# A change to a kernel

A Trainium2 kernel in raw Bass. Each change is traced through the code before it is run; then its result is given, and at the end why.

## The inputs

From the reference program:

~~~python
D_MODEL = 2048
BATCH = 1
SEQ = 256
DEPTH = 2
N_META = 16
N_A = DEPTH // 2
N_B = DEPTH - N_A
HG_KDIM = 128
HG_HEADS = D_MODEL // HG_KDIM
HG_FDIM = HG_HEADS * HG_KDIM
HG_VDIM = D_MODEL // HG_HEADS
CHUNK = 64
FOX_HEADS = 16
FOX_HDIM = D_MODEL // FOX_HEADS
Q_BLOCK = 128
EPS = 1e-6
MASK_VALUE = -1e30
DEPTH_2 = 1
HYENA_WIDTH = 1024
HYENA_ORDER = 2
HYENA_EMB = 33
HYENA_FILTER_HIDDEN = 64
HYENA_FAST_DECAY = 0.3
HYENA_SLOW_DECAY = 1.5
HYENA_TARGET = 1e-2
MLSTM_WIDTH = 1024
MLSTM_HEADS = 4
MLSTM_HEAD_DIM = MLSTM_WIDTH // MLSTM_HEADS
MLSTM_CHUNK = 128
N_MLSTM_GATES = 4 * MLSTM_HEADS
SHORT_CONV = 3
SHORT_CONV_CH = 3 * HYENA_WIDTH + 2 * MLSTM_WIDTH
IN_COLS = SHORT_CONV_CH + 2 * MLSTM_WIDTH + N_MLSTM_GATES + 2 * D_MODEL
FFN_HIDDEN = -(-8 * D_MODEL // (3 * 256)) * 256
RMS_EPS = 1e-6
_drawn_inputs = setup_inputs
def setup_inputs(seed=0):
    out = dict(first_inputs(seed))
    for name, value in second_inputs(seed + 1).items():
        if name != "x":
            out[name + "_2"] = value
    return out
def setup_inputs(seed=0):
    import zlib
    import numpy as np
    out = dict(_drawn_inputs(seed))
    spreads = {}
    factors = {'gamma_lb': 6.844,
     'a_norm': 3.129,
     'a_out_norm': 4.174,
     'kv_norm': 8.0,
     'fox_b_f': 4.451,
     'fox_k_norm': 8.0,
     'b_norm': 8.0,
     'b_q_norm': 8.0,
     'filt_freq1_2': 30.072,
     'filt_freq2_2': 30.968,
     'norm1_w_2': 8.0,
     'w_in_2': 3.483,
     'conv_w_2': 3.466,
     'conv_b_2': 64.0,
     'filt_w1_2': 3.624,
     'filt_b1_2': 4.386,
     'filt_w2_2': 3.616,
     'filt_b2_2': 8.0,
     'filt_w3_2': 3.584,
     'hyena_bias_2': 5.976,
     'mlstm_gate_bias_2': 64.0,
     'w_branch_a_2': 3.52,
     'w_branch_b_2': 64.0,
     'w_out_2': 3.473,
     'norm2_w_2': 64.0,
     'w_gate_up_2': 33.992,
     'w_down_2': 34.008}
    for name, (base, spread) in spreads.items():
        noise = np.random.default_rng([zlib.crc32(name.encode()), seed]).standard_normal(out[name].shape)
        drawn = base * np.exp(spread * noise) if base else spread * noise
        out[name] = jnp.asarray(drawn.astype(out[name].dtype))
    for name, factor in factors.items():
        out[name] = (out[name] * factor).astype(out[name].dtype)
    return out
~~~

## The kernel

This version passes the check below. Parts that the changes do not touch are left out, as marked.

~~~python
from contextlib import ExitStack
import numpy as np
import concourse.bass as bass
from concourse import mybir
F32 = mybir.dt.float32
F32R = mybir.dt.float32r
U32 = mybir.dt.uint32
ALU = mybir.AluOpType
ACT = mybir.ActivationFunctionType
X = mybir.AxisListType.X
P = 128
D = 2048
NT = D // P
META, SEQ = 16, 256
T = META + SEQ
# ... lines 16 to 30 left out
for _name, _w in (("a_norm", NT), ("a_out_norm", NT), ("kv_norm", NT), ("k_norm", NT), ("b_norm", NT),
# ... lines 32 to 42 left out
class Product:
# ... lines 44 to 52 left out
    def first(self, gg, c):
        return self.c0 + gg * self.k_chunks + c
    def slot(self, gg, c):
        return self.first(gg, c) % RING
    def index(self, p, gg, c):
        return p * (2 * self.k_chunks) + self.first(gg, c)
    def landings(self, p, gg, c):
        return p * (2 * self.k_chunks // RING) + (self.first(gg, c) // RING + 1)
# ... lines 61 to 66 left out
def layout():
    Product.chunks, Product.uses = 0, [0, 0]
    p = {}
    p["a_in"] = Product(8, 8, 0, T)
    p["a_out"] = Product(2, 8, 0, T)
# ... lines 72 to 83 left out
def program(nc, stream, h_in, params, consts, masks_a, mask_fox, mask_ml, dft, windows, z_pos, w1, w2, w3, out):
    prod = layout()
    n_chunks = Product.chunks
    assert n_chunks % RING == 0 and tuple(stream.shape) == (n_chunks, P, CHUNK)
    pieces = {"a_in": 4, "a_out": 4, "kv": 4, "b_in": 4, "b_out": HEADS, "w2": 4, "branches": 4, "out2": 4,
              "gate_up": 4}
    piece0, x_split = {}, {}
    total = 0
    for name, n in pieces.items():
        piece0[name], total = total, total + n
        x_split[name] = total
    with ExitStack() as ctx:
        sems = {}
        def S(name):
            if name not in sems:
                sems[name] = ctx.enter_context(nc.semaphore(name))
            return sems[name]
# ... lines 101 to 113 left out
        ones = cst[:, 128:256]
        PS = ctx.enter_context(nc.psum_tensor("PS", [P, 8, 512], F32))
# ... lines 116 to 143 left out
        XH = sb(ctx, "XH", [P, NT, T], F32R)
        XL = sb(ctx, "XL", [P, NT, T], F32R)
        with ExitStack() as ph:
            AQ = sb(ph, "AQ", [P, NT, T])
            AF = sb(ph, "AF", [P, NT, T])
            AV = sb(ph, "AV", [P, NT, T])
            AZ = sb(ph, "AZ", [P, NT, T])
            AB = sb(ph, "AB", [P, NT, T])
# ... lines 152 to 203 left out
        for name in ("a_in", "a_out", "kv", "b_in", "w2", "out2", "gate_up"):
            prod[name].x_ready = piece0[name]
        prod["br_b"].x_ready = piece0["branches"]
        prod["br_a"].x_ready = piece0["branches"] + 2
        prod["b_in"].full_rms = True
        sums_after = [prod["a_in"], prod["kv"], prod["w2"], prod["gate_up"], prod["down"]]
        sum_bank = (7, 7, 7, 7, 3)
# ... lines 211 to 218 left out
        def follow(eng, q, chunk, before, parts, mid=lambda: None, at=2, early={}):
            def group(p, gg, then):
                for c in range(q.k_chunks):
                    if then is before and c in early:
                        early[c]()
                    chunk(q, p, gg, c)
                    if c == (at if then is before else 2):
                        then()
            then, p0 = before, 0
            for pairs, after in parts:
                group(p0, 0, then)
                if p0 == 0:
                    mid()
                group(p0, 1, lambda: after(p0, 0))
                if pairs == 2:
                    group(p0 + 1, 0, lambda: after(p0, 1))
                    group(p0 + 1, 1, lambda: after(p0 + 1, 0))
                elif pairs > 2:
                    with eng.Fori(p0 + 1, p0 + pairs) as p:
                        group(p, 0, lambda: after(p - 1, 1))
                        group(p, 1, lambda: after(p, 0))
                p0 += pairs
                then = (lambda last, do: lambda: do(last, 1))(p0 - 1, after)
            return then
        @block.sync
        def _(sp):
# ... lines 245 to 248 left out
            for q in range(4):
                sp.dma_start(H[:, 4 * q:4 * q + 4, :], h_in[:, 4 * q:4 * q + 4, :]).then_inc(S(f"h_landed{q}"), 16)
                weights(q, slice(q, q + 1))
                if q == 1:
                    sp.dma_start(cst[:, :], consts).then_inc(S("consts_landed"), 16)
# ... lines 254 to 263 left out
        def _(gp):
            gp.dma_start(zp[:, :], z_pos).then_inc(S("mlp_landed"), 16)
            gp.dma_start(f_w[0:EMB, 0, :], w1).then_inc(S("mlp_landed"), 16)
            gp.dma_start(f_w[:, 1, :], w2).then_inc(S("mlp_landed"), 16)
            gp.dma_start(a_m[:, :, :], masks_a).then_inc(S("masks_a_landed"), 16)
            def fold_squares(i, scratch, n):
                for half in range(2):
                    gp.wait_ge(S("squares"), 4 * i + 2 * half + 2)
# ... lines 272 to 284 stand in the diff
                gp.tensor_tensor(w[:, 2, :], AF[:, h, :], w[:, 2, :], ALU.mult).then_inc(S("a_state_in"), 1)
                gp.tensor_tensor(w[:, 3, :], AQ[:, h, :], w[:, 3, :], ALU.mult).then_inc(S("a_state_in"), 1)
            fold_squares(1, AB, T)
            gp.wait_ge(S("xl_ready"), x_split["kv"])
            gp.dma_start(fox_m[:, :], mask_fox).then_inc(S("mask_fox_landed"), 16)
            gp.wait_ge(S("xl_ready"), x_split["w2"])
            gp.dma_start(ml_m[:, :, :, :], mask_ml).then_inc(S("mask_ml_landed"), 16)
            gp.dma_start(dftm[:, :, :, :], dft).then_inc(S("dft_landed"), 16)
            fold_squares(2, MG, SEQ)
            w3_halves = w3.rearrange("p (b h n) -> h p b n", h=2, n=512)
            gp.wait_ge(S("m_vt"), 4)
            gp.dma_start(w3_0[:, :, :], w3_halves[0]).then_inc(S("w3_landed0"), 16)
            gp.wait_ge(S("m_num"), 2 * MH)
            gp.dma_start(y_win[:, :, :, :], windows[:, :, :, 0:512]).then_inc(S("window_landed0"), 16)
            gp.wait_ge(S("m_out"), MH)
            gp.dma_start(w3_1[:, :, :], w3_halves[1]).then_inc(S("w3_landed1"), 16)
            gp.wait_ge(S("y_windowed"), 4 * 2)
            gp.dma_start(y_win[:, :, :, :], windows[:, :, :, 512:1024]).then_inc(S("window_landed1"), 16)
            fold_squares(3, g_scratch, SEQ)
        @block.scalar
        def _(act):
            n_self = [0]
            def own(ins, name=None, count=None):
                if name is None:
                    n_self[0] += 1
                name, count = name or "act_own", count or n_self[0]
                ins.then_inc(S(name), 1)
                act.wait_ge(S(name), count)
            def chunk(q, p, gg, c):
# ... lines 314 to 323 left out
            def through(q, dst, p_first, func, name):
                def after(p, gg):
                    act.wait_ge(bank_free[gg], p + (q.use0[gg] + 2))
                    t = dst[:, bass.ds((p - p_first) * 8 + 4 * gg, 4), 0:q.tokens]
                    act.activation(t, t, func).then_inc(S(name), 1)
                return after
            def nothing(p, gg):
                pass
            def squares(q, scratch, tok0, n):
                act.activation(scratch[:, 4 * q:4 * q + 4, 0:n], H[:, 4 * q:4 * q + 4, tok0:tok0 + n],
                               ACT.Square).then_inc(S("squares"), 1)
            def scaled_input(name, i, scratch, tok0, n):
# ... lines 336 to 340 left out
                if i[1] is not None:
                    for q in range(4):
                        act.wait_ge(S("xl_ready"), piece0[name] + q + 1)
                        squares(q, scratch, tok0, n)
            def rms(i, n):
                act.wait_ge(S("sum_ready"), i + 1)
                act.activation(small[:, 0, 0:n], PS[:, sum_bank[i], 0:n], ACT.Sqrt, bias=eps_t[:, :], scale=1.0 / D)\
                    .then_inc(S("rms_ready"), 1)
            def filter_sine(layer):
                act.wait_ge(S("f_arg"), layer + 1)
                act.activation(h2T[:, :] if layer else f_t[:, 3, :], f_t[:, 0, :], ACT.Sin)\
                    .then_inc(S("f_sin"), 1)
            def a_piece(k):
                def do():
# ... lines 355 to 375 stand in the diff
                    after(p, gg)
                    if gg == 0:
                        act.wait_ge(S("a_forget"), 4 * quarter + 4)
                        act.activation(AB[:, 4 * quarter:4 * quarter + 4, :], AF[:, 4 * quarter:4 * quarter + 4, :],
# ... lines 380 to 386 stand in the diff
                act.wait_ge(S("a_diff"), 4 * (h + 1))
                own(act.activation(w[:, 1, :], w[:, 0, :], ACT.Exp, scale=-1.0), "a_exp", 4 * h + 1)
                act.activation(w[:, 0, :], w[:, 0, :], ACT.Exp).then_inc(S("a_exp"), 1)
                act.activation(w[:, 2, :], w[:, 2, :], ACT.Exp).then_inc(S("a_exp"), 1)
                act.activation(w[:, 3, :], AB[:, h, :], ACT.Exp).then_inc(S("a_exp"), 1)
            def a_mix():
                tail()
                act.wait_ge(S("a_summed"), HEADS)
                act.activation(dec[:, :, :], AB[:, :, 15::64], ACT.Exp).then_inc(S("a_decay"), 1)
                a_exps(0)
                for i in range(HEADS + 2):
# ... lines 398 to 406 left out
                    if i >= 2:
# ... lines 408 to 410 left out
                            act.wait_ge(S("a_osum"), h - 1)
                        act.activation(a_SQ[h % 2][:, :], PS[:, 7, 0:T], ACT.Square).then_inc(S("a_oe"), 1)
                        act.activation(AQ[:, h, :], PS[:, 7, 0:T], ACT.Copy).then_inc(S("a_oe"), 1)
                act.wait_ge(S("a_osum"), HEADS)
                act.activation(a_rms[:, 0, :], PS[0:HEADS, 5, 0:T], ACT.Sqrt, bias=eps_t[0:HEADS, :], scale=1.0 / P)\
                    .then_inc(S("a_rms"), 1)
                for g in range(4):
# ... lines 418 to 424 stand in the diff
            def b_mid():
                act.wait_ge(S("f_abs"), 1)
                own(act.activation(F_row[:, 2, :], F_row[:, 1, :], ACT.Exp, scale=-1.0))
                act.activation(F_row[:, 3, :], F_row[:, 2, :], ACT.Ln, bias=ones[0:HEADS, 0:1]).then_inc(S("f_ln"), 1)
            q = prod["b_in"]
            tail_b = follow(act, q, chunk, lambda: scaled_input("b_in", (2, None), BN, META, SEQ),
                            [(2, nothing), (2, through(q, BZ, 2, ACT.Silu, "b_act"))], b_mid, at=1)
# ... lines 432 to 466 left out
            follow(act, prod["b_out"], chunk, b_mix, [(2, nothing)])
            q = prod["w2"]
            def silu_qk(p, gg):
                act.wait_ge(S("conv_step"), p * 24 + (12 * gg + 12))
                dst = QK[:, bass.ds((p - 3) * 8 + 4 * gg, 4), :]
                act.activation(dst, dst, ACT.Silu).then_inc(S("m_qk"), 1)
            tail_w2 = follow(act, q, chunk, lambda: scaled_input("w2", (3, 2), MG, META, SEQ),
                             [(3, nothing), (2, silu_qk), (1, nothing), (1, through(q, MO, 6, ACT.Sigmoid, "m_o")),
                              (4, through(q, MG, 7, ACT.Sigmoid, "merge_gates"))], lambda: rms(2, SEQ))
            mini(prod["gates"])
            def mixers():
# ... lines 478 to 485 left out
                act.activation(MR[:, :, 3, :], MR[:, :, 3, :], ACT.Ln, bias=ones[0:MH, 0:1]).then_inc(S("m_ln"), 1)
# ... lines 487 to 531 left out
            follow(act, prod["br_b"], chunk, mixers, [(2, nothing)], at=3, early={2: tail_w2})
# ... lines 533 to 540 left out
            follow(act, prod["br_a"], chunk, lambda: None, [(2, mixed_group)])
# ... lines 542 to 544 left out
            follow(act, prod["out2"], chunk, split_mixed, [(2, nothing)])
            q = prod["gate_up"]
            def gate_up(p, gg):
                if gg == 0:
                    act.wait_ge(bank_free[0], p + (q.use0[0] + 2))
                    act.activation(g_s[:, :, :], g_s[:, :, :], ACT.Silu).then_inc(S("g_silu"), 1)
# ... lines 551 to 553 left out
            tail_gu = follow(act, q, chunk, lambda: scaled_input("gate_up", (4, 3), g_scratch, META, SEQ),
                             [(11, gate_up)], lambda: rms(3, SEQ))
            def final_squares(p, gg):
                act.wait_ge(bank_free[gg], p + (prod["down"].use0[gg] + 2))
                squares(2 * p + gg, f_sq, META, SEQ)
            follow(act, prod["down"], chunk, tail_gu, [(2, final_squares)])()
            rms(4, SEQ)
        @block.vector
        def _(dve):
            n_self = [0]
            def own(ins, name=None, count=None):
                if name is None:
                    n_self[0] += 1
                name, count = name or "dve_own", count or n_self[0]
                ins.then_inc(S(name), 1)
                dve.wait_ge(S(name), count)
# ... lines 570 to 574 left out
            def chunk(q, p, gg, c):
# ... lines 576 to 587 left out
            def nothing(p, gg):
                pass
            def scaled(q, dst, p_first):
                def after(p, gg):
                    group_done(dve, q, p, gg)
                    rs = small[:, 1, T - q.tokens:T] if q.full_rms else small[:, 1, 0:q.tokens]
                    dve.tensor_tensor(dst[:, bass.ds((p - p_first) * 8 + 4 * gg, 4), 0:q.tokens],
                                      bank_group(gg, q.tokens), rs.unsqueeze(1).to_broadcast([P, GROUP, q.tokens]),
                                      ALU.mult).then_inc(bank_free[gg], 1)
                return after
# ... lines 598 to 601 left out
            def residual(q, gain, scratch, tok0, n):
                def after(p, gg):
                    group_done(dve, q, p, gg)
                    dst = H[:, p * 8 + 4 * gg:p * 8 + 4 * gg + 4, T - q.tokens:T]
                    dve.tensor_tensor(dst, dst, bank_group(gg, q.tokens), ALU.add).then_inc(bank_free[gg], 1)
                    dve.wait_ge(bank_free[gg], p + (q.use0[gg] + 2))
                    if (p, gg) != (1, 1):
                        gained(2 * p + gg, gain, scratch, tok0, n)
                return after
# ... lines 611 to 618 left out
            def lo_piece(name, k, src, n):
                dve.wait_ge(S("xh_ready"), piece0[name] + k + 1)
                dve.tensor_tensor(XL[:, 4 * k:4 * k + 4, 0:n], src, XH[:, 4 * k:4 * k + 4, 0:n].bitcast(F32),
                                  ALU.subtract).then_inc(S("xl_ready"), 1)
            def rms(i, n):
                dve.wait_ge(S("rms_ready"), i + 1)
# ... lines 625 to 632 left out
            def filter_argument(layer):
                dve.wait_ge(S("f_mm"), layer + 1)
                own(dve.tensor_scalar(f_t[:, 1, :], PS[rows, 6, 0:SEQ], pc(f"filt_b{layer + 1}", 0, rows),
                                      pc(f"filt_f{layer + 1}", 0, rows), ALU.add, ALU.mult))
                own(dve.tensor_scalar(f_t[:, 2, :], f_t[:, 1, :], 1 / (2 * np.pi), ROUND, ALU.mult, ALU.add))
                own(dve.tensor_scalar(f_t[:, 2, :], f_t[:, 2, :], -ROUND, None, ALU.add))
                for part in (TWO_PI_A, TWO_PI_B, TWO_PI_C):
                    own(dve.scalar_tensor_tensor(out=f_t[:, 1, :], in0=f_t[:, 2, :], scalar=-part, in1=f_t[:, 1, :],
                                                 op0=ALU.mult, op1=ALU.add))
                dve.tensor_scalar(f_t[:, 0, :], f_t[:, 1, :], PI_BELOW, -PI_BELOW, ALU.min, ALU.max)\
                    .then_inc(S("f_arg"), 1)
            q = prod["a_in"]
            def a_piece(k):
                def do():
                    dve.wait_ge(S(f"h_landed{k}"), 16)
# ... lines 648 to 657 stand in the diff
                dve.tensor_tensor(gam[:, 1, :], g0, gam[:, 0, :], ALU.subtract).then_inc(S("gam_diff"), 1)
                dve.tensor_tensor(gam[:, 2, :], g1, gam[:, 0, :], ALU.subtract).then_inc(S("gam_diff"), 1)
                dve.wait_ge(S("gam_exp"), 1)
                own(dve.tensor_tensor(gam[:, 0, :], gam[:, 3, :], gam[:, 4, :], ALU.add))
# ... lines 662 to 667 stand in the diff
                def after(p, gg):
                    evacuate(p, gg)
                    if gg == 0:
                        if quarter == 0:
                            dve.wait_ge(S("masks_a_landed"), 16)
                        dve.wait_ge(S("a_act"), 8)
                        for h in hs:
                            dve.tensor_scalar(AF[:, h, :], AF[:, h, :], gam[:, 6, h:h + 1], gam[:, 5, h:h + 1],
                                              ALU.mult, ALU.add).then_inc(S("a_forget"), 1)
                        dve.wait_ge(S("a_log"), quarter + 1)
                        dve.tensor_scalar(AF[:, 4 * quarter:4 * quarter + 4, :], AF[:, 4 * quarter:4 * quarter + 4, :],
                                          -1.0, 1.0, ALU.mult, ALU.add).then_inc(S("a_keys"), 1)
                        for h in hs:
# ... lines 681 to 689 stand in the diff
                    dve.wait_ge(S("a_o"), h - 3)
                chunks = AB[:, h, META:].rearrange("p (c t) -> p c t", c=4)
                middle = AB[:, h, META + 31::64].unsqueeze(2).to_broadcast([P, 4, 64])
                last = AB[:, h, META + 63::64].unsqueeze(2).to_broadcast([P, 4, 64])
                dve.tensor_tensor(w[:, 0, META:].rearrange("p (c t) -> p c t", c=4), chunks, middle, ALU.subtract)\
                    .then_inc(S("a_diff"), 1)
                dve.tensor_copy(w[:, 0, 0:META], AB[:, h, 0:META]).then_inc(S("a_diff"), 1)
                dve.tensor_tensor(w[:, 2, META:].rearrange("p (c t) -> p c t", c=4), last, chunks, ALU.subtract)\
                    .then_inc(S("a_diff"), 1)
                dve.tensor_tensor(w[:, 2, 0:META], AB[:, h, META - 1:META].to_broadcast([P, META]), AB[:, h, 0:META],
                                  ALU.subtract).then_inc(S("a_diff"), 1)
            def a_intra(h):
                w = W4[h % 4]
                dve.wait_ge(S("a_exp"), 4 * (h + 1))
                dve.tensor_tensor(w[:, 0, :], AQ[:, h, :], w[:, 0, :], ALU.mult).then_inc(S("a_intra"), 1)
                dve.tensor_tensor(w[:, 1, :], AF[:, h, :], w[:, 1, :], ALU.mult).then_inc(S("a_intra"), 1)
            def a_mix():
                tail()
                dve.wait_ge(S("a_summed"), HEADS)
                dve.wait_ge(chunk_used, prod["a_out"].c0 + RING)
# ... lines 710 to 715 left out
                for i in range(HEADS + 1):
# ... lines 717 to 734 left out
                    if i >= 1:
# ... lines 736 to 743 left out
                        for c in range(1, 4):
                            ins = dve.scalar_tensor_tensor(out=ss[:, c, :], in0=ss[:, c - 1, :], scalar=dec[:, h, c:c + 1],
                                                           in1=PS[:, 6, 128 * c:128 * c + 128], op0=ALU.mult,
                                                           op1=ALU.add)
# ... lines 748 to 752 left out
                dve.wait_ge(S("a_act"), 12)
                dve.reciprocal(a_rms[:, 1, :], a_rms[:, 0, :]).then_inc(S("a_rrms"), 1)
                for g in range(5):
                    if g < 4:
                        dve.wait_ge(S("a_spread"), g + 1)
                        for k in range(4):
                            h = 4 * g + k
                            own_last(dve.scalar_tensor_tensor(out=AQ[:, h, :], in0=AQ[:, h, :], scalar=pc("a_out_norm", h),
                                                              in1=PS[:, 4 * (g % 2) + k, 0:T], op0=ALU.mult, op1=ALU.mult))
                        own_wait()
                        dst = AQ[:, 4 * g:4 * g + 4, :]
                        dve.tensor_tensor(dst, dst, AZ[:, 4 * g:4 * g + 4, :], ALU.mult).then_inc(S("a_gated"), 1)
                    if g >= 1:
                        k = g - 1
# ... lines 767 to 773 stand in the diff
            def kv_mid():
                rms(1, T)
                for k in range(4):
                    gained(k, "b_norm", BN, META, SEQ)
            q = prod["kv"]
            tail_kv = follow(dve, q, chunk, kv_input, [(2, scaled(q, BK, 0)), (2, scaled(q, BV, 2))], kv_mid)
            mini(prod["fl"])
            q = prod["b_in"]
            def b_input():
# ... lines 783 to 787 left out
                own(dve.tensor_scalar(F_row[:, 0, :], F_row[:, 0, :], pc("b_f", 0, slice(0, HEADS)), None, ALU.add))
# ... lines 789 to 793 left out
            def b_mid():
# ... lines 795 to 797 left out
                own(dve.tensor_tensor_scan(F_row[:, 5, :], ones[0:HEADS, 0:1].to_broadcast([HEADS, T]), F_row[:, 4, :], 0.0,
                                           ALU.mult, ALU.add), "f_sum", 1)
# ... lines 800 to 804 left out
            tail_b = follow(dve, q, chunk, b_input, [(2, scaled(q, BQ, 0)), (2, scaled(q, BZ, 2))], b_mid, at=1)
            def b_logits(h):
# ... lines 807 to 812 left out
                for i, (a, b) in enumerate(((0, 144), (144, 416))):
                    dve.scalar_tensor_tensor(out=b_L[s][:, a:b], in0=PS[:, 2 + s, a:b],
                                             scalar=b_FQ[:, HEADS * i + h:HEADS * i + h + 1],
                                             in1=fox_m[:, a:b], op0=ALU.add, op1=ALU.add).then_inc(S("b_logit"), 1)
# ... lines 817 to 833 left out
            def b_mix():
# ... lines 835 to 845 left out
                for i in range(HEADS + 3):
# ... lines 847 to 863 left out
                    if i >= 3:
                        h = i - 3
                        dve.wait_ge(S("xh_ready"), piece0["b_out"] + h + 1)
                        dve.tensor_tensor(XL[:, h, 0:SEQ], b_Y[h % 3][:, :], XH[:, h, 0:SEQ].bitcast(F32),
                                          ALU.subtract).then_inc(S("xl_ready"), 1)
            tail_b = follow(dve, prod["b_out"], chunk, b_mix, [(2, residual(prod["b_out"], "norm1", MG, META, SEQ))])
            q = prod["w2"]
            def conv(dst_tiles, tile0):
                rest = MG[:, 2 * NT - GROUP:2 * NT, :]
                def after(p, gg):
                    group_done(dve, q, p, gg)
                    dve.tensor_tensor(rest, bank_group(gg, SEQ),
                                      small[:, 1, 0:SEQ].unsqueeze(1).to_broadcast([P, GROUP, SEQ]), ALU.mult)\
                        .then_inc(bank_free[gg], 1)
                    dve.wait_ge(bank_free[gg], p + (q.use0[gg] + 2))
                    def dst(j, a, b):
                        return dst_tiles[:, bass.ds(p * 8 + (4 * gg + j - tile0), 1), a:b].rearrange("p o t -> p (o t)")
                    def src(j, a, b):
                        return rest[:, j, a:b]
                    def col(name, j, k=0):
                        return par[:, bass.ds(p * 8 + (4 * gg + j + COLS[name] + 40 * k), 1)]
                    steps = p * 24 + 12 * gg
                    for j in range(GROUP):
                        dve.tensor_scalar(dst(j, 0, SEQ), src(j, 0, SEQ), col("conv_w", j, 1), col("conv_b", j),
                                          ALU.mult, ALU.add).then_inc(S("conv_step"), 1)
                    dve.wait_ge(S("conv_step"), steps + 4)
                    for j in range(GROUP):
                        dve.scalar_tensor_tensor(out=dst(j, 1, SEQ), in0=src(j, 0, SEQ - 1), scalar=col("conv_w", j, 0),
                                                 in1=dst(j, 1, SEQ), op0=ALU.mult, op1=ALU.add)\
                            .then_inc(S("conv_step"), 1)
                    dve.wait_ge(S("conv_step"), steps + 8)
                    for j in range(GROUP):
                        dve.scalar_tensor_tensor(out=dst(j, 0, SEQ - 1), in0=src(j, 1, SEQ), scalar=col("conv_w", j, 2),
                                                 in1=dst(j, 0, SEQ - 1), op0=ALU.mult, op1=ALU.add)\
                            .then_inc(S("conv_step"), 1)
                    dve.wait_ge(S("conv_step"), steps + 12)
                return after
# ... lines 901 to 903 left out
            tail_w2 = follow(dve, q, chunk, w2_input,
                             [(3, conv(HY, 0)), (2, conv(QK, 3 * HT)), (1, scaled(q, MV, 5)), (1, scaled(q, MO, 6)),
                              (4, scaled(q, MG, 7))], lambda: rms(2, SEQ))
            mini(prod["gates"])
            def mlstm():
# ... lines 909 to 918 left out
                one = ones[0:MH, 0:1].to_broadcast([MH, SEQ])
                def way(d, k):
                    return MR[:, 0, k, :] if d == 0 else MR[:, 1, k, ::-1]
                for d in range(2):
                    own(dve.tensor_tensor_scan(way(d, 2), one, way(d, 1), 0.0, ALU.mult, ALU.add))
# ... lines 924 to 930 left out
                for n in range(2 * MH + 1):
                    if n < 2 * MH:
# ... lines 933 to 936 left out
                        dve.tensor_tensor(m_NM[s][:, :, :], PS[:, 2 + s, 0:SEQ].unsqueeze(1).to_broadcast([P, 2, SEQ]),
                                          ml_m[:, d, :, :], ALU.add).then_inc(S("m_arg"), 1)
# ... lines 939 to 956 left out
                for h in range(MH):
# ... lines 958 to 963 left out
                    own(dve.tensor_tensor(fw, fw, bw, ALU.add))
# ... lines 965 to 968 left out
            def hyena():
                def windowed(u):
# ... lines 971 to 979 left out
                    own(dve.tensor_tensor(y_SUM[:, :, :], y_FB[:, 0, :, :], y_FB[:, 1, :, :], ALU.add),
# ... lines 981 to 983 left out
                def spectra_product(u):
# ... lines 985 to 989 left out
                    for part in range(n_parts):
# ... lines 991 to 1002 left out
                        own(dve.tensor_tensor(t1, t1, k0, ALU.add), "y_spectrum", 2 * (u + part) + 2)
                    dve.sem_inc(S("y_prod"), 1)
                def gated(u):
                    half, o = u // 2, u % 2
                    dve.wait_ge(S("y_inv"), u + 1)
                    for j in range(4):
                        t = 4 * half + j
                        own_last(dve.scalar_tensor_tensor(out=HY[:, t, :], in0=HY[:, t, :],
# ... lines 1011 to 1013 left out
                                                          op0=ALU.mult, op1=ALU.add))
# ... lines 1015 to 1032 left out
            def branch(q, second):
                def after(p, gg):
                    group_done(dve, q, p, gg)
                    a = MG[:, bass.ds(p * 8 + 4 * gg, 4), :]
                    b = MG[:, bass.ds(p * 8 + (4 * gg + NT), 4), :]
                    if second:
                        dve.tensor_tensor(a, a, bank_group(gg, SEQ), ALU.mult).then_inc(bank_free[gg], 1)
                        dve.wait_ge(bank_free[gg], p + (q.use0[gg] + 2))
                        dve.tensor_tensor(a, a, b, ALU.add).then_inc(S("mixed"), 1)
                        if p == 0:
                            mixed_piece(gg)
                    else:
                        dve.wait_ge(S("merge_gates"), 8)
                        dve.tensor_tensor(b, b, bank_group(gg, SEQ), ALU.mult).then_inc(bank_free[gg], 1)
                return after
# ... lines 1048 to 1050 left out
            tail_b = follow(dve, prod["br_b"], chunk, mixers, [(2, branch(prod["br_b"], False))], at=3,
                            early={2: tail_w2})
            tail2 = follow(dve, prod["br_a"], chunk, tail_b, [(2, branch(prod["br_a"], True))])
# ... lines 1054 to 1057 left out
            tail_o = follow(dve, prod["out2"], chunk, split_mixed, [(2, residual(prod["out2"], "norm2", g_scratch, META, SEQ))])
# ... lines 1059 to 1076 left out
            tail_gu = follow(dve, q, chunk, ffn_input, [(11, gate_up)], lambda: rms(3, SEQ))
            follow(dve, prod["down"], chunk, tail_gu, [(2, residual(prod["down"], "norm_f", f_xg, META, SEQ))])()
# ... lines 1079 to 1085 left out
        def _(pe):
# ... lines 1087 to 1090 left out
            def product(q, xh=XH, xl=XL, between={}, pieces=None):
                def pair(p, first):
                    for gg in range(2):
                        pe.wait_ge(bank_free[gg], p + (q.use0[gg] + 1))
                        for c in range(q.k_chunks):
                            s = q.slot(gg, c)
                            pe.wait_ge(lo_ready, q.index(p, gg, c) + (RING + 1))
                            for kk in range(2):
                                k = 2 * c + kk
                                x = q.x_tile + k
                                if first and gg == 0 and k % pieces[2] == 0:
                                    pe.wait_ge(S(pieces[0]), pieces[1] + k // pieces[2] + 1)
                                for j in range(GROUP):
                                    col = slice(512 * kk + 128 * j, 512 * kk + 128 * j + 128)
                                    ins = passes(4 * gg + j, q.tokens, hi[s][:, col], lo[s][:, col],
                                                 xh[:, x, 0:q.tokens], xl[:, x, 0:q.tokens],
                                                 k == 0, k == 2 * q.k_chunks - 1)
                            ins.then_inc(chunk_used, 1)
                            if first and gg == 0 and c in between:
                                between[c]()
                if pieces is None:
                    pieces = ("xl_ready", q.x_ready, 4)
                pair(0, True)
                with pe.Fori(1, q.pairs) as p:
                    pair(p, False)
            def mini(m):
                pe.wait_ge(bank_free[0], m.use0[0] + 1)
                for c in range(2):
                    s = (m.c0 + c) % RING
                    pe.wait_ge(lo_ready, m.c0 + c + RING + 1)
                    for kk in range(8):
                        k = 8 * c + kk
                        col = slice(128 * kk, 128 * kk + 128)
# ... lines 1124 to 1129 stand in the diff
                else:
                    pe.wait_ge(bank_free[0], sums_after[i].use0[0] + 3)
                tiles_left = 2 if i < 4 else NT
                for k in range(tiles_left):
                    if i < 4 and k == 0:
                        pe.wait_ge(S("squares_folded"), i + 1)
                    elif i == 4 and k % 4 == 0:
                        pe.wait_ge(S("squares"), 4 * i + k // 4 + 1)
                    ins = pe.matmul(PS[:, sum_bank[i], 0:n], ones, scratch[:, k, 0:n], start=k == 0,
                                    stop=k == tiles_left - 1)
                ins.then_inc(S("sum_ready"), 1)
                if i < 4:
                    pe.wait_ge(S("rms_ready"), i + 1)
            pe.sem_inc(chunk_used, RING)
            pe.sem_inc(bank_free[0], 1)
            pe.sem_inc(bank_free[1], 1)
            def filter_layer_1():
                pe.wait_ge(S("mlp_landed"), 48)
                pe.matmul(PS[0:FILT, 6, 0:SEQ], f_w[0:EMB, 0, :], zp[:, :], start=True, stop=True).then_inc(S("f_mm"), 1)
# ... lines 1149 to 1158 stand in the diff
                    return t[0:16, 256:384]
                r = slice(0, 128) if rows is None else rows
                return t[r, 128 * (blk - 1):128 * blk]
            def a_turn(h):
                s, w = h % 2, W4[h % 4]
                if h >= 2:
                    pe.wait_ge(S("a_v"), 2 * (h - 1))
                for blk, (a, b, _) in enumerate(blocks):
                    ins = pe.transpose(PS[0:b - a, s, 128 * blk:128 * blk + 128], AV[:, h, a:b], ident)
# ... lines 1168 to 1212 left out
            for gg in range(2):
                pe.wait_ge(bank_free[gg], prod["a_out"].use0[gg] + 1)
# ... lines 1215 to 1222 left out
                    a_norms(i - 3)
            pe.wait_ge(S("a_rrms"), 1)
            for g in range(4):
                if g >= 2:
                    pe.wait_ge(S("a_gated"), g - 1)
                for k in range(4):
# ... lines 1229 to 1235 stand in the diff
            for gg in range(2):
                pe.wait_ge(bank_free[gg], prod["b_out"].use0[gg] + 1)
            pe.wait_ge(S("f_sum"), 1)
            for i, (a, b) in enumerate(((16, 144), (144, 272))):
                ins = pe.transpose(PS[:, 2, HEADS * i:HEADS * i + HEADS], F_row[:, 5, a:b], ident[0:HEADS, 0:HEADS])
            ins.then_inc(S("f_t"), 1)
# ... lines 1242 to 1309 left out
            product(prod["b_out"], pieces=("xl_ready", piece0["b_out"], 1))
            product(prod["w2"], between={5: lambda: squares_sum(2, MG, SEQ)})
# ... lines 1312 to 1441 left out
            product(prod["br_b"], between={3: lambda: pe.wait_ge(S("y_out"), 4)})
            product(prod["br_a"])
            product(prod["out2"])
            product(prod["gate_up"], between={5: lambda: squares_sum(3, g_scratch, SEQ)})
            product(prod["down"], GH, GL, pieces=("gl_ready", 0, 4))
            squares_sum(4, f_sq, SEQ)
# ... lines 1448 to 1491 left out
def lay_out(v):
# ... lines 1493 to 1508 left out
    for name, key in (("a_norm", "a_norm"), ("a_out_norm", "a_out_norm"), ("kv_norm", "kv_norm"), ("k_norm", "fox_k_norm"),
# ... lines 1510 to 1533 left out
~~~

## The check

Each version is built for the chip and then run in the instruction-level simulator with its race detector on. The run must end, and the outputs must be finite and agree with the reference within bounds. A version can fail by a data race, a semaphore race, a deadlock, NaN or inf, wrong values, a read of memory that it has not written, or a refusal by the build. The simulator fills memory that was never written with NaN and refuses most reads of bytes that still belong to an earlier tile.

## Change 1, to the kernel above

~~~diff
--- before.py
+++ after.py
@@ -272,13 +272,12 @@
                     t = scratch[:, 8 * half:8 * half + 4, 0:n]
                     gp.tensor_tensor(t, t, scratch[:, 8 * half + 4:8 * half + 8, 0:n], ALU.add)\
                         .then_inc(S("squares_adding"), 1)
-                gp.wait_ge(S("squares_adding"), 3 * i + 2)
+                gp.wait_ge(S("squares_adding"), 3 * (i - 1) + 2)
                 t = scratch[:, 0:4, 0:n]
                 gp.tensor_tensor(t, t, scratch[:, 8:12, 0:n], ALU.add).then_inc(S("squares_adding"), 1)
-                gp.wait_ge(S("squares_adding"), 3 * i + 3)
+                gp.wait_ge(S("squares_adding"), 3 * (i - 1) + 3)
                 t = scratch[:, 0:2, 0:n]
                 gp.tensor_tensor(t, t, scratch[:, 2:4, 0:n], ALU.add).then_inc(S("squares_folded"), 1)
-            fold_squares(0, AB, T)
             for h in range(HEADS):
                 gp.wait_ge(S("a_exp"), 4 * (h + 1))
                 w = W4[h % 4]
@@ -355,21 +354,28 @@
                     act.wait_ge(S("xg_ready"), 4 * k + 4)
                     act.activation(XH[:, 4 * k:4 * k + 4, :], AB[:, 4 * k:4 * k + 4, :], ACT.Copy).then_inc(S("xh_ready"), 1)
                 return do
-            def a_squares():
-                for k in range(4):
-                    act.wait_ge(S("xl_ready"), piece0["a_in"] + k + 1)
-                    squares(k, AB, 0, T)
+            def a_square(k):
+                return lambda: squares(k, AV, 0, T)
+            def a_last_squares():
+                squares(2, AV, 0, T)
+                squares(3, AV, 0, T)
             a_early = {c: a_piece(k) for k, c in enumerate((0, 1, 3, 5))}
-            a_early[6] = a_squares
-            a_early[7] = lambda: filter_sine(0)
-            def a_mid():
-                filter_sine(1)
+            a_early[2] = a_square(0)
+            a_early[4] = a_square(1)
+            a_early[6] = a_last_squares
+            def a_first_sums():
                 act.wait_ge(S("eps_set"), 1)
                 rms(0, T)
                 act.wait_ge(S("gam_diff"), 2)
                 act.activation(gam[:, 3:5, :], gam[:, 1:3, :], ACT.Exp).then_inc(S("gam_exp"), 1)
+            def first(do, after):
+                def both(p, gg):
+                    if (p, gg) == (0, 0):
+                        do()
+                    after(p, gg)
+                return both
             q = prod["a_in"]
-            fs = [through(q, AQ, 0, ACT.Silu, "a_act"), through(q, AF, 2, ACT.Sigmoid, "a_act"), nothing,
+            fs = [first(a_first_sums, through(q, AQ, 0, ACT.Silu, "a_act")), through(q, AF, 2, ACT.Sigmoid, "a_act"), nothing,
                   through(q, AZ, 6, ACT.Silu, "a_act")]
             def with_log(after, quarter):
                 def both(p, gg):
@@ -380,7 +386,7 @@
                                        ACT.Ln).then_inc(S("a_log"), 1)
                 return both
             tail = follow(act, q, chunk, lambda: None,
-                          [(2, fs[0]), (2, fs[1])] + [(1, with_log(fs[2 + i // 2], i)) for i in range(4)], a_mid,
+                          [(2, fs[0]), (2, fs[1])] + [(1, with_log(fs[2 + i // 2], i)) for i in range(4)],
                           early=a_early)
             def a_exps(h):
                 w = W4[h % 4]
@@ -418,7 +424,8 @@
                     act.wait_ge(S("a_gated"), g + 1)
                     act.activation(XH[:, 4 * g:4 * g + 4, :], AQ[:, 4 * g:4 * g + 4, :], ACT.Copy)\
                         .then_inc(S("xh_ready"), 1)
-            follow(act, prod["a_out"], chunk, a_mix, [(2, nothing)])
+            follow(act, prod["a_out"], chunk, a_mix, [(2, first(lambda: filter_sine(1), nothing))],
+                   early={5: lambda: filter_sine(0)})
             follow(act, prod["kv"], chunk, lambda: scaled_input("kv", (1, 1), AB, 0, T), [(4, nothing)],
                    lambda: rms(1, T))
             mini(prod["fl"])
@@ -648,10 +655,17 @@
                     gained(k, "a_norm", AB, 0, T)
                     lo_piece("a_in", k, AB[:, 4 * k:4 * k + 4, :], T)
                 return do
+            def a_fold(k):
+                dve.wait_ge(S("squares"), k + 1)
+                t = AV[:, 0:4, :]
+                own(dve.tensor_tensor(t, t, AV[:, 4 * k:4 * k + 4, :], ALU.add), "squares_summed", k)
+            def a_fold_rest():
+                a_fold(2)
+                a_fold(3)
             a_early = {c: a_piece(k) for k, c in enumerate((0, 1, 3, 5))}
-            a_early[6] = lambda: filter_argument(0)
-            def a_mid():
-                filter_argument(1)
+            a_early[6] = lambda: a_fold(1)
+            a_early[7] = a_fold_rest
+            def a_first_sums():
                 rms(0, T)
                 g0, g1 = (par[:, COLS[f"gamma{i}"]:COLS[f"gamma{i}"] + NT] for i in range(2))
                 own(dve.tensor_tensor(gam[:, 0, :], g0, g1, ALU.max))
@@ -662,6 +676,10 @@
                 own(dve.reciprocal(gam[:, 0, :], gam[:, 0, :]))
                 own(dve.tensor_tensor(gam[:, 5, :], gam[:, 3, :], gam[:, 0, :], ALU.mult))
                 own(dve.tensor_scalar(gam[:, 6, :], gam[:, 5, :], -1.0, 1.0, ALU.mult, ALU.add))
+            def with_sums(p, gg):
+                if (p, gg) == (0, 0):
+                    a_first_sums()
+                scaled(q, AQ, 0)(p, gg)
             def forget(quarter):
                 hs = range(4 * quarter, 4 * quarter + 4)
                 evacuate = scaled(q, AV, 4) if quarter < 2 else scaled(q, AZ, 6)
@@ -681,9 +699,8 @@
                             dve.tensor_tensor_scan(AB[:, h, :], a_m[:, 1, :], AB[:, h, :], 0.0, ALU.mult, ALU.add)\
                                 .then_inc(S("a_summed"), 1)
                 return after
-            tail = follow(dve, q, chunk, lambda: None, [(2, scaled(q, AQ, 0)), (2, scaled(q, AF, 2))]
-                          + [(1, forget(i)) for i in range(4)], a_mid,
-                          early=a_early)
+            tail = follow(dve, q, chunk, lambda: None, [(2, with_sums), (2, scaled(q, AF, 2))]
+                          + [(1, forget(i)) for i in range(4)], early=a_early)
             def a_diffs(h):
                 w = W4[h % 4]
                 if h >= 4:
@@ -767,7 +784,8 @@
                         dve.wait_ge(S("xh_ready"), piece0["a_out"] + g)
                         dve.tensor_tensor(XL[:, 4 * k:4 * k + 4, :], AQ[:, 4 * k:4 * k + 4, :],
                                           XH[:, 4 * k:4 * k + 4, :].bitcast(F32), ALU.subtract).then_inc(S("xl_ready"), 1)
-            tail = follow(dve, prod["a_out"], chunk, a_mix, [(2, residual(prod["a_out"], "kv_norm", AB, 0, T))])
+            tail = follow(dve, prod["a_out"], chunk, a_mix, [(2, residual(prod["a_out"], "kv_norm", AB, 0, T))],
+                          early={4: lambda: filter_argument(0), 7: lambda: filter_argument(1)})
             def kv_input():
                 tail()
                 scaled_input("kv", "kv_norm", AB, 0, T, 1)
@@ -1124,6 +1142,12 @@
                         ins = passes(0, m.tokens, hi[s][:, col], lo[s][:, col], XH[:, k, 0:m.tokens],
                                      XL[:, k, 0:m.tokens], k == 0, k == NT - 1)
                     ins.then_inc(chunk_used, 1)
+            def squares_sum_first():
+                pe.wait_ge(S("consts_landed"), 16)
+                pe.wait_ge(S("squares_summed"), 3)
+                for k in range(4):
+                    ins = pe.matmul(PS[:, sum_bank[0], 0:T], ones, AV[:, k, :], start=k == 0, stop=k == 3)
+                ins.then_inc(S("sum_ready"), 1)
             def squares_sum(i, scratch, n):
                 if i < 4:
                     pe.wait_ge(bank_free[1], sums_after[i].use0[1] + 1)
@@ -1149,10 +1173,7 @@
             def filter_layer_2():
                 pe.wait_ge(S("f_sin"), 1)
                 pe.matmul(PS[0:FILT, 6, 0:SEQ], f_w[:, 1, :], f_t[:, 3, :], start=True, stop=True).then_inc(S("f_mm"), 1)
-                pe.wait_ge(S("consts_landed"), 16)
-                squares_sum(0, AB, T)
-                pe.wait_ge(S("f_arg"), 2)
-            product(prod["a_in"], between={3: filter_layer_1, 7: filter_layer_2})
+            product(prod["a_in"], between={6: squares_sum_first, 7: lambda: pe.wait_ge(S("rms_ready"), 1)})
             blocks = ((0, 16, 0), (16, 144, 0), (144, 272, 128))
             def a_rows(t, blk, rows=None):
                 if blk == 0:
@@ -1229,7 +1250,7 @@
                     ins = pe.matmul(PS[:, 4 * (g % 2) + k, 0:T], pick(4 * g + k, HEADS), a_rms[:, 1, :], start=True, stop=True)
                 ins.then_inc(S("a_spread"), 1)
             pe.wait_ge(S("a_gated"), 3)
-            product(prod["a_out"])
+            product(prod["a_out"], between={1: filter_layer_1, 5: filter_layer_2, 7: lambda: pe.wait_ge(S("f_arg"), 2)})
             product(prod["kv"], between={5: lambda: squares_sum(1, AB, T)})
             mini(prod["fl"])
             product(prod["b_in"])
~~~

### Trace

1. The hunks, in order.
 - GpSimd `fold_squares`: `squares_adding` targets become `3 * (i - 1) + 2` and `+ 3`; the call `fold_squares(0, AB, T)` is removed.
 - Scalar, a_in: squares of H go to AV at early chunks 2, 4 and 6; the RMS (bank 7) and gamma exponentials move into the first `after`. Both filter sines move to a_out (chunk 5 and the first `after`).
 - Vector, a_in: `a_fold(1..3)` add AV quarters into AV[:, 0:4], semaphore `squares_summed`; the RMS and gamma work moves into `with_sums`. The filter arguments move to a_out, chunks 4 and 7.
 - Tensor: new `squares_sum_first` (AV into bank 7) after chunk 6, and a wait on `rms_ready` after chunk 7. The filter matmuls (bank 6) move to a_out after chunks 1 and 5, with an `f_arg` wait after 7.

2. Are H and AV written before they are read? ScalarE `a_square(0)` runs at chunk 2, after `a_piece(0)` waited for `xg_ready` 4. VectorE produced that count from H after `h_landed0`. Squares 1 come after piece 1 (chunk 1), squares 2 after piece 2 (chunk 3), squares 3 after piece 3 (chunk 5). Each H read is therefore ordered behind its DMA. `a_fold(1)` waits for `squares` 2, fold 2 for 3, and fold 3 for 4. Each fold is followed by its own wait (`squares_summed` 1, 2, 3), which a same-engine read-after-write on VectorE needs. TensorE waits for 3. Closed.

3. Is AV overwritten too soon by V? `forget(0)` writes AV through `scaled(q, AV, 4)`, after VectorE has passed `rms_ready` 1. ScalarE raised that after `sum_ready` 1, which the last AV matmul raised. Closed.

4. Can the a_in delay deadlock? TensorE stops after chunk 7 for `rms_ready`. ScalarE reaches `rms(0, T)` after chunk 10, the third of group (0, 1). Chunk 10 reuses the slot of chunk 10 − RING. RING's line is left out, but br_b uses `at=3` with mixers that TensorE runs before `product(prod["br_b"])`, so four chunks must be prepared ahead and RING is at least 4. Chunk 6 or earlier is already used, so ScalarE and VectorE both get there. The sum lies in bank 7, and group 1 starts writing that bank only after `rms_ready`. Closed.

5. Gamma: VectorE passes `rms(0, T)`, raises `gam_diff` to 2 and waits for `gam_exp`. ScalarE raises `rms_ready` first, waits for `gam_diff` 2, then raises `gam_exp`. Only afterwards does ScalarE wait for the bank to be evacuated. There is no cycle. The test `(p, gg) == (0, 0)` sees Python integers here, because these parts have two pairs and use no `Fori`.

6. The filter chain in a_out: TensorE raises `f_mm` 1 after chunk 1; VectorE at chunk 4 gives `f_arg` 1; ScalarE at chunk 5 gives `f_sin` 1. TensorE after chunk 5 raises `f_mm` 2; VectorE before chunk 7 gives `f_arg` 2; TensorE after chunk 7 waits for it. Each engine has delivered the chunks needed before it stops. The chain has no cycle.

7. Is bank 6 free when `filter_layer_1` writes `PS[0:FILT, 6, 0:SEQ]` after chunk 1 of a_out? Just before, the spread loop writes `PS[:, 4 * (g % 2) + k, 0:T]`. With g = 3 and k = 2 that is bank 6. VectorE reads it as `in1=PS[:, 4 * (g % 2) + k, 0:T]` during its g = 3 pass and then raises `a_gated` to 4.
 TensorE waits only for `a_gated` 3 before the product, which covers g = 2 and banks 0 to 3. Chunk 0 waits for `xl_ready` 4 + 0 + 1 = 5, the piece with k = 0, made in VectorE's g = 1 pass. Chunk 1 holds k = 2 and 3, neither a multiple of 4, so there is no further piece wait. Its `lo_ready` count was raised before `a_mix`, since chunks 0 to 2 precede it with `at=2`. `filter_layer_1` itself waits only for `mlp_landed` 48.

8. Could another wait supply the missing order? The chunk 2 piece (count 6) comes from g = 2. The chunk 4 piece (count 7), made at the end of g = 3, would be the first to cover the bank 6 read, but it comes after chunk 1. `bank_free[0]` concerns earlier a_in use. Nothing printed orders VectorE's g = 3 read before the filter matmul. The two touch partitions 0 to FILT − 1 and columns 0 to 255 in common. The Trainium skill's PSUM page says TensorE writing against VectorE on one bank and quadrant must be guarded by semaphore, because the hardware does not arbitrate. This is an unordered write against a read of live data. The sixteen tiles of chunks 0 and 1 may give VectorE time in practice, but elapsed time is not an ordering edge.

9. The remaining hunk: do the `squares_folded` counts still agree after fold 0 is gone? Each `fold_squares` raises `squares_adding` by 2 + 1, so fold 1 now waits for 2 and 3, fold 2 for 5 and 6; the new targets fit. But each fold raises `squares_folded` once, and fold 1 now brings it to 1. TensorE's line is unchanged: `pe.wait_ge(S("squares_folded"), i + 1)`. In kv, `squares_sum(1, AB, T)` therefore waits for 2.
 Only fold 2 could supply the second count. It waits for `squares` 10, and those squares come from `scaled_input("w2", ...)`, behind kv on ScalarE. ScalarE's kv `rms(1, T)` waits for `sum_ready` 2, which the stalled TensorE raises. The wait is never met: a certain hang, were the run to reach it.

10. Weighing. Two faults stand. The bank 6 race lies in a_out after chunk 1, earlier in the program; the missing order holds on every schedule, so a detector based on ordering meets it first. The `squares_folded` hang comes later, at chunk 5 of kv, and is equally certain. A detector that looked only at actual overlap in time could miss the first and stop on the second. The forecast is a data race on PSUM bank 6 between the relocated filter matmul and VectorE's last spread read, with the hang as the next most likely report.

Verdict before the run: it fails with a data race (chance of passing: 2 in 100).

### Result

The version failed with a data race.

~~~text
PsumBankConflict: PSUM bank conflict (core 0): PE WRITE(PS) and the earlier DVE READ(PS) both use PSUM bank 6, partitions 0-31, and nothing orders them: the earlier instruction is DVE instruction #462 and engine PE is only synchronized with DVE instructions through #458.
Prior Instruction I-4004 : DVE TensorScalarPtr out=[dt.float32@AQ_set+3808:[[4352, 128], [1, 272]]] in=[dt.float32@AQ_set+3808:[[4352, 128], [1, 272]], dt.float32@par_set+30:[[358, 128], [1, 1]], dt.float32@PS_set+3072:[[4096, 128], [1, 272]]] op0=AluOpType.mult reverse0=False op1=AluOpType.mult reverse1=False apply_transpose=False is_tensor_scalar_addr=False is_scalar_tensor_tensor=True is_tensor_tensor_scan=False negate_second_output=False  update:S[dve_own]++1
Current Instruction I-8633 :  PE Matmult wait:S[mlp_landed]>=48 out=[dt.float32@PS_set+3072:[[4096, 64], [1, 256]]] in=[dt.float32@zp_set:[[256, 33], [1, 256]], dt.float32@f_w_set:[[128, 33], [1, 64]]] start_tensor_calc=True stop_tensor_calc=True tile_size=(64, 64) tile_position=(0, 0)  update:S[f_mm]++1
~~~

## Trying a fix

Steps 7 and 8 found this fault: PE Matmult I-8633 with `wait:S[mlp_landed]>=48` is `filter_layer_1`; DVE #462, I-4004, reads bank 6, while PE is ordered only through #458. PE needs `a_gated` 4 there, before its write. Step 9's `squares_folded` slip needs `i`.

~~~diff
--- before.py
+++ after.py
@@ -1157,5 +1157,5 @@
                 for k in range(tiles_left):
                     if i < 4 and k == 0:
-                        pe.wait_ge(S("squares_folded"), i + 1)
+                        pe.wait_ge(S("squares_folded"), i)
                     elif i == 4 and k % 4 == 0:
                         pe.wait_ge(S("squares"), 4 * i + k // 4 + 1)
@@ -1170,4 +1170,5 @@
             def filter_layer_1():
                 pe.wait_ge(S("mlp_landed"), 48)
+                pe.wait_ge(S("a_gated"), 4)
                 pe.matmul(PS[0:FILT, 6, 0:SEQ], f_w[0:EMB, 0, :], zp[:, :], start=True, stop=True).then_inc(S("f_mm"), 1)
             def filter_layer_2():
~~~

VectorE raises `a_gated` to 4 after `own_wait()` covers all four g = 3 reads, so bank 6 is free. It does so inside `a_mix`, needing `a_spread` 4 but no `f_mm`, so the new wait closes no cycle. Folds 1, 2 and 3 now meet counts 1, 2 and 3. The remaining risk is a hidden fault in left-out lines, such as a filter tile sharing bytes with another tile during a_out; a pass is the likelier outcome. Chance of passing: 86 in 100.

The patched version passed the check.

The run confirms that the two edits together pass; the patched version was not run on a chip. The `a_gated` wait cures the race, because it orders the write behind the reads. It gives up some overlap: chunk 2 of a_out needs only `xl_ready` 6 and could start before VectorE's g = 3 gating, and now waits for it. The `squares_folded` edit rests on recounting, since no run tested it alone. `own_wait` is defined in left-out lines.

## Why change 1 failed

The rule that decides is in the message: two engines on one PSUM bank and the same partitions need an order between them. The Trainium skill's PSUM page agrees, and asks for a semaphore by bank and quadrant.

Before the change the filter matmul stood in a_in, ahead of the spread reads in TensorE's program. A chip could also give wrong results: `PSUM_COLLISION` and wrong data if the two accesses meet, or live values overwritten if the write comes before the read.

The trace in hindsight. The forecast was right. Step 7 decided it. Step 8 is wrong that `xl_ready` 7, at chunk 4, is the first later count to cover the read. With `at=2`, VectorE prepares chunk 3 only after `a_mix`, so by step 7's own reading the `lo_ready` wait of chunk 3 covers it sooner; the line that raises `lo_ready` is left out. That wait too comes after chunk 1, so the verdict stands. Step 4 rests partly on a guess: RING's value and the mixers' place on TensorE are left out.

The first result settles the doubt about the bank 6 order. It does not reach step 9's hang, which no run showed.

To carry over. When a matmul is moved between phases of a kernel, list the other engines' reads and writes of its PSUM bank, on the same partitions, around the new place, and check that a wait or a chain of waits orders the matmul against each of them.
